# A change to a kernel

A Trainium2 kernel in raw Bass. Each change is traced through the code before it is run; then its result is given, and at the end why.

## The inputs

From the reference program:

~~~python
D_MODEL = 1024
BATCH = 1
SEQ = 128
DEPTH = 2
DEC_BATCH = 1
DEC_SEQ = 512
PAST_LEN = 128
GRID_W = 64
HEAD_DIM = 64
NA_HEADS = 4
NA_WIN_ROWS = 8
NA_WIN_COLS = 16
NA_QCOLS = 16
NA_KCOLS = 32
POOL_GROUPS = 4
POOL_GW = 64
POOL_WINDOWS = (2, 4, 8, 16)
MLA_HEADS = 4
MLA_Q_RANK = 256
MLA_KV_RANK = 128
MLA_NOPE = 64
MLA_ROPE = 32
MLA_V = 64
SWA_HEADS = 4
SWA_KV_HEADS = 2
SWA_WINDOW = 128
SWA_BLOCK = 128
D_FF = 4 * D_MODEL
Q_BLOCK = 128
ROPE_THETA = 10000.0
EPS = 1e-6
NEG = -1e30
IN_SIZES = (NA_HEADS * HEAD_DIM, NA_HEADS * HEAD_DIM, NA_HEADS * HEAD_DIM,
            POOL_GROUPS * POOL_GW,
            MLA_Q_RANK, MLA_KV_RANK, MLA_ROPE,
            SWA_HEADS * HEAD_DIM, SWA_KV_HEADS * HEAD_DIM, SWA_KV_HEADS * HEAD_DIM)
IN_COLS = sum(IN_SIZES)
MIX_WIDTH = NA_HEADS * HEAD_DIM + POOL_GROUPS * POOL_GW + MLA_HEADS * MLA_V + SWA_HEADS * HEAD_DIM
kernel_name = 'hybrid_dit_parallel_heads_step'
~~~

The reference program's inputs, by name, type and shape:

~~~text
x_prompt: float32 [1, 128, 1024]
x_sample: float32 [1, 512, 1024]
cache_na_k: float32 [1, 2, 128, 4, 64]
cache_na_v: float32 [1, 2, 128, 4, 64]
cache_mla_ckv: float32 [1, 2, 128, 128]
cache_mla_kpe: float32 [1, 2, 128, 32]
cache_swa_k: float32 [1, 2, 128, 2, 64]
cache_swa_v: float32 [1, 2, 128, 2, 64]
c: float32 [1, 1024]
c_ctx: float32 [1024]
norm1: float32 [2, 1024]
norm2: float32 [2, 1024]
w_ada: float32 [2, 1024, 6144]
b_ada: float32 [2, 6144]
w_in: float32 [2, 1024, 1952]
w_out: float32 [2, 1024, 1024]
na_q_norm: float32 [2, 64]
na_k_norm: float32 [2, 64]
na_rpb: float32 [2, 4, 15, 31]
pool_w: float32 [2, 4, 64, 64]
pool_scale: float32 [2, 256]
mla_q_a_norm: float32 [2, 256]
mla_w_uq: float32 [2, 256, 384]
mla_kv_norm: float32 [2, 128]
mla_w_ukv: float32 [2, 128, 512]
mla_q_norm: float32 [2, 96]
mla_k_norm: float32 [2, 96]
swa_q_norm: float32 [2, 64]
swa_k_norm: float32 [2, 64]
swa_sink: float32 [2, 4]
mlp_w1: float32 [2, 1024, 4096]
mlp_w2: float32 [2, 4096, 1024]
~~~

## The kernel

This version passes the check below. Parts that the changes do not touch are left out, as marked.

~~~python
from contextlib import ExitStack
import numpy as np
import concourse.bass as bass
from concourse import mybir
ALU = mybir.AluOpType
ACT = mybir.ActivationFunctionType
AX_X = mybir.AxisListType.X
F32 = mybir.dt.float32
F32R = mybir.dt.float32r
P = 128
D = 1024
KC = D // P
DEPTH = 2
CTX, LAT, PAST = 128, 512, 128
NTOK = CTX + LAT
NT = NTOK // P
# ... lines 17 to 19 left out
ROWS = LAT // GRID_W
HD = 64
D_FF = 4 * D
EPS = 1e-6
# ... lines 24 to 27 left out
EDGE = P + REACH
KV_RANK, Q_RANK, NOPE, ROPE, DV = 128, 256, 64, 32, 64
# ... lines 30 to 40 stand in the diff
ADA_GROUPS = (2, 0, 3, 1)
OWN, OVER_MIX, FIRST, ROOM = 2, 2, 6, 10
# ... lines 43 to 55 left out
def ada_before(u):
    return [v for v in range(u) if ada_place(v) == ada_place(u)]
# ... lines 58 to 64 stand in the diff
         "mla_q_norm": 96, "mla_k_norm": 96, "mla_kv_norm": 128, "swa_sink": 4}
GAIN_AT = dict(zip(GAINS, np.cumsum([0, *GAINS.values()])[:-1].tolist()))
NGAIN = sum(GAINS.values())
# ... lines 68 to 74 stand in the diff
            for j in range(2):
                out += [(l, "w1", g + 1, j)] * (g + 1 < GROUPS) + [(l, "w2", g, j)]
# ... lines 77 to 89 left out
def psum_steps():
    proj, trans, acc = [], [], []
    trans += [("x", c, "dve") for c in range(2)] + [("vec", l, "act") for l in range(DEPTH)]
# ... lines 93 to 99 stand in the diff
        trans += [(l, n, h, "act") for n in ("naq", "nak", "swq") for h in range(2)] + [(l, "swk", 0, "act")]
        acc += [(l, "win", c, "act") for c in range(2)] + [(l, "mix", c, "dve") for c in range(2)]
# ... lines 102 to 114 left out
        self.at = {s[:-1]: i for i, s in enumerate(steps)}
# ... lines 116 to 120 left out
        self.eng, self.own, self.count = eng, own, {}
    def __call__(self, ins, sem=None):
        sem = self.own if sem is None else sem
# ... lines 124 to 127 left out
def hybrid_kernel(nc, a, o):
    units = weight_units()
    proj, trans, acc = psum_steps()
    proj_at = {s: i for i, s in enumerate(proj)}
# ... lines 132 to 135 left out
        before = sum(2 if p[1] == "C" else 1 for p in pairs[:i])
# ... lines 137 to 139 left out
    def at(name, off, shape, dt=F32):
        size = int(np.prod(shape[1:]))
        assert off + size <= room, (name, off + size, room)
        return nc.alloc_sbuf_tensor_at(name, shape, dt, offset=base + 4 * off)
# ... lines 144 to 152 left out
    w_hi = sb("w_hi", [P, 2, WU], F32R)
    w_lo = sb("w_lo", [P, 2, WU], F32R)
# ... lines 155 to 162 left out
    gains = sb("gains", [P, NGAIN])
# ... lines 164 to 169 left out
    vcol = sb("vcol", [P, DEPTH, NVEC])
# ... lines 171 to 173 left out
    cexp = sb("cexp", [P, 16])
    hstat = sb("hstat", [P, 24])
# ... lines 176 to 183 left out
    A0 = top[0]
    x_in = at("x_in", A0, [P, NT, D])
    vec_in = at("vec_in", A0 + NT * D, [P, DEPTH, P])
# ... lines 187 to 211 left out
    c_v = at("c_v", A0 + 5632, [P, NT + 1, 256])
    T0 = A0 + 7168
    cq_st = at("cq_st", T0, [P, NT, Q_RANK])
    ckv_st = at("ckv_st", T0 + 8480, [P, NT, KV_RANK + ROPE])
    q_st = at("q_st", T0, [P, NT, 4 * QK])
    k_st = at("k_st", T0 + 2080, [P, NT + 1, 4, QK])
    cqT_hi = at("cqT_hi", T0 + 4384, [P, 2, NTOK], F32R)
# ... lines 219 to 231 stand in the diff
    a_k = at("a_k", A0 + 2560, [P, 2, NTOK + PAST])
    a_v = at("a_v", A0 + 4096, [P, NCB, 2, 256])
# ... lines 234 to 237 left out
    d_v = at("d_v", A0 + 11520, [P, NT + 1, P])
    T1 = A0 + 12288
# ... lines 240 to 246 stand in the diff
    pool_band = at("pool_band", T1 + 2560, [P, 4, 2, EDGE])
    H_HI, H_LO = KC * NTOK, 2 * KC * NTOK
# ... lines 249 to 255 stand in the diff
        ps = ctx.enter_context(nc.psum_tensor("ps", [P, 4096], F32))
        rpb_pad = nc.dram_tensor("rpb_pad", (DEPTH, 60, 64), F32).ap()
        nav_rows = nc.dram_tensor("nav_rows", (DEPTH, LAT, 256), F32).ap()
        def sem(name):
            return ctx.enter_context(nc.semaphore(name))
        x_in_dma, vec_dma, const_dma, gain_dma = sem("x_in_dma"), sem("vec_dma"), sem("const_dma"), sem("gain_dma")
        cache_dma, pool_w_dma = sem("cache_dma"), sem("pool_w_dma")
        w_dma = [sem("w_dma0"), sem("w_dma1")]
# ... lines 264 to 269 left out
        out_st0, out_st1, out_ckv = sem("out_st0"), sem("out_st1"), sem("out_ckv")
        out_y = sem("out_y")
        consts_set = sem("consts_set")
# ... lines 273 to 278 stand in the diff
        w_hi_ready, p_read, t_act, m_act = sem("w_hi_ready"), sem("p_read"), sem("t_act"), sem("m_act")
        cond_exp, ada_rows, sq_ready, sqrt_ready = sem("cond_exp"), sem("ada_rows"), sem("sq_ready"), sem("sqrt_ready")
        h_hi_ready, st_sq, st_sqrt, t_hi = sem("h_hi_ready"), sem("st_sq"), sem("st_sqrt"), sem("t_hi")
# ... lines 282 to 284 left out
        w_lo_ready, t_dve, m_dve, y_read = sem("w_lo_ready"), sem("t_dve"), sem("m_dve"), sem("y_read")
        cond_ready, ada_reduced, tok_ready = sem("cond_ready"), sem("ada_reduced"), sem("tok_ready")
# ... lines 287 to 289 left out
        h_lo_ready, st_mean, st_normed = sem("h_lo_ready"), sem("st_mean"), sem("st_normed")
# ... lines 291 to 297 left out
        def bank(b, n=512):
            return ps[:, 512 * b:512 * b + n]
# ... lines 300 to 304 left out
        def trans_view(i, width):
            b = 2 if i % 2 == 0 else 6
            if trans[i][0] == "out":
                b = 2 * (i % 2)
            return ps[:, 512 * b:512 * b + width]
# ... lines 310 to 324 left out
        def nav_tile(l, b, j):
# ... lines 326 to 332 stand in the diff
            return 1 if is_plain(n) else NBLK.get(units[n][1], 1)
        def splits(n, b=None):
            return sum(blocks_of(m) for m in range(n)) + (blocks_of(n) if b is None else b + 1)
# ... lines 336 to 384 left out
        def wait_unit_done(eng, n):
            u = units[n]
            l, kind = u[0], u[1]
            if kind in ("w1", "w2"):
                g, j = u[2], u[3]
                if kind == "w1":
                    eng.wait_ge(plain_done, 2 * PLAIN * l + 2 * j + 2)
                else:
                    eng.wait_ge(y_done, (l * GROUPS + g) * KC + 4 * j + 4)
            elif kind == "wo":
# ... lines 395 to 410 stand in the diff
                return k_st[:, :, :, :].rearrange("p t h w -> p (t h) w")
            b = {"naq": 0, "nak": 1, "nav": 0, "swq": 1, "swkv": 0}[n]
            if n == "swkv":
# ... lines 414 to 423 stand in the diff
                return sq_k[:, :].rearrange("p (g w) -> p g w", w=NOPE)
# ... lines 425 to 456 left out
        def wait_ada(eng, u):
            eng.wait_ge(ada_dma[ada_place(u)], 16 * (len(ada_before(u)) + 1))
# ... lines 459 to 465 stand in the diff
        ONE_BANK = [(("turn", k // 5), None) if k % 5 == 4 else (None, ("unit", k - k // 5)) for k in range(20)]
# ... lines 467 to 489 left out
        def build_table(do, eng, b, sem):
# ... lines 491 to 494 left out
            do(eng.tensor_tensor(a_table[b][:, :, :, :], bias, mask.broadcast_to([P, 4, 8, KCOLS]), ALU.add), sem)
# ... lines 496 to 503 stand in the diff
                if n >= 2:
                    sp.wait_ge(w_lo_ready, splits(n - 2))
                u = units[n]
                l, kind = u[0], u[1]
                dst = w_raw[:, n % 2, :]
                if kind == "up":
                    sp.dma_start(dst[:, 0:768].rearrange("p (k c) -> p k c", k=2),
                                 a["mla_w_uq"][l].rearrange("(k p) c -> p k c", p=P)).then_inc(w_dma[n % 2], 16)
                    sp.dma_start(dst[:, 768:1280], a["mla_w_ukv"][l]).then_inc(w_dma[n % 2], 16)
                    return
                if kind == "w2":
                    g, j = u[2], u[3]
                    src = a["mlp_w2"][l, 512 * g:512 * g + 512, 512 * j:512 * j + 512]
                    sp.dma_start(dst.rearrange("p (k c) -> p k c", k=GC),
                                 src.rearrange("(k p) c -> p k c", p=P)).then_inc(w_dma[n % 2], 16)
                    return
                if kind == "wo":
                    src = a["w_out"][l, :, UW * u[2]:UW * u[2] + UW]
                    dst = dst.rearrange("p (k c) -> p k c", k=KC)
                    sp.dma_start(dst[:, 0:6, :], src[0:768].rearrange("(k p) c -> p k c", p=P)).then_inc(w_dma[n % 2], 16)
                    for h in range(2):
                        r = 768 + P * h
# ... lines 526 to 531 stand in the diff
                else:
                    src = a["w_in"][l, :, COLS[kind]:COLS[kind] + unit_width(n) // KC]
                sp.dma_start(dst[:, 0:unit_width(n)].rearrange("p (k c) -> p k c", k=KC),
                             src.rearrange("(k p) c -> p k c", p=P)).then_inc(w_dma[n % 2], 16)
# ... lines 536 to 542 left out
            def load_adas(first, ks):
                for k in ks:
# ... lines 545 to 554 stand in the diff
            sp.wait_ge(t_done, trans_ix.at[("x", KC - 1)] + 1)
# ... lines 556 to 562 left out
            for l in range(DEPTH):
# ... lines 564 to 573 left out
                for name, w in GAINS.items():
                    sp.dma_start(gains[:, GAIN_AT[name]:GAIN_AT[name] + w],
                                 a[name][l].unsqueeze(0).broadcast_to([P, w])).then_inc(gain_dma, 16)
# ... lines 577 to 581 left out
                for g in range(4):
# ... lines 583 to 592 stand in the diff
                sp.dma_start(a_vx[:, 1, :], a["cache_na_v"][0, l].rearrange("t h d -> t (h d)")).then_inc(ad_cache_dma, 16)
                sp.dma_start(d_v[:, NT, :], a["cache_swa_v"][0, l].rearrange("t h d -> t (h d)")).then_inc(ad_cache_dma, 16)
                sp.wait_ge(rpb_dma, 32 * DEPTH)
                for r in range(ROWS):
                    src = bass.AP(rpb_pad.tensor, offset=(60 * l + 4 * r) * 64, ap=[[1, QC], [64, 32], [1, 48]])
# ... lines 598 to 679 left out
        def _(act):
            do = Linked(act, act_chain)
            def copy(out, in_, sem=None, scale=None):
                if scale is None:
                    do(nc.scalar.activation(out, in_, ACT.Copy), sem)
                else:
                    do(nc.scalar.activation(out, in_, ACT.Copy, scale=scale), sem)
            def split_hi(n):
                if n >= len(units):
                    return
                act.wait_ge(w_dma[n % 2], dma_count(n))
                if n >= 2:
                    wait_unit_done(act, n - 2)
                w = unit_width(n)
                copy(w_hi[:, n % 2, 0:w], w_raw[:, n % 2, 0:w], w_hi_ready)
# ... lines 695 to 709 left out
            def ada_ticks(first, ks):
                for k in ks:
                    ada_tick(first, k)
# ... lines 713 to 725 left out
            def first_norm(l):
                if l:
                    load_sqrt()
                    for c in range(KC):
                        act.wait_ge(y_read, (l * GROUPS - 1) * KC + c + 1)
# ... lines 731 to 736 stand in the diff
                    root_x(0)
# ... lines 738 to 740 left out
                    split_hi(0)
# ... lines 742 to 749 stand in the diff
                else:
                    parts = (("b11", 0, 0, CTX, 0), ("b11", 1, CTX, HALF, CTX), ("b12", 1, 0, HALF, HALF))
                for k, (name, m, s, e, at0) in enumerate(parts):
                    do(nc.scalar.activation(x_of("raw", name)[:, c // 2, s:e], xT[:, c, at0:at0 + e - s], ACT.Copy,
                                            scale=acol[:, c, m:m + 1]), x_scaled if k != 1 else None)
# ... lines 755 to 773 left out
            def evacuate(l, n, t, dst, src_cols):
                i = proj_at[(l, n, t)]
                act.wait_ge(p_done, i + 1)
# ... lines 777 to 793 stand in the diff
            def root(l, n):
                act.wait_ge(st_mean, norm_at(l, n) + 1)
                do(nc.scalar.activation(hstat[:, :], hstat[:, :], ACT.Sqrt), st_sqrt)
            def turn(l, n, part):
# ... lines 798 to 806 stand in the diff
                    copy(c_k[0:QK, part, :], trans_view(i, NTOK + PAST)[0:QK], t_act, scale=gcol[0:QK, 1:2])
                elif n == "naq":
                    v = trans_view(i, NTOK)
                    copy(a_q[:, part, 0:CTX], v[:, 0:CTX])
                    copy(a_q[:, part, CTX:NTOK].rearrange("p (b r c) -> p r b c", b=NCB, r=ROWS),
                         v[:, CTX:NTOK].rearrange("p (r b c) -> p r b c", r=ROWS, b=NCB), t_act)
                elif n == "swq":
                    v = trans_view(i, NTOK)
                    r = 64 * part
                    copy(d_q[r:r + 64, 0, :], v[0:64])
                    copy(d_q[r:r + 64, 1, :], v[64:128], t_act)
                elif n == "nak":
                    copy(a_k[:, part, :], trans_view(i, NTOK + PAST), t_act)
                else:
                    copy(d_k[:, :], trans_view(i, NTOK + PAST), t_act)
            def attention(l, kind_list, behind_exps={}):
# ... lines 823 to 855 left out
                for j in range(len(todo) + lag + 1):
# ... lines 857 to 866 left out
                    if kind_list == "AD" and j < len(todo):
# ... lines 868 to 873 stand in the diff
            for l in range(DEPTH):
# ... lines 875 to 881 stand in the diff
            for l in range(DEPTH):
                U = 45 * l
                late = 48 * l + 16
                first_norm(l)
                def unit(n, name, dst, cols, root_of=None, tiles=NT, split=True, first=0):
                    if split:
                        split_hi(U + n + 1)
                    for t in range(first, tiles):
# ... lines 890 to 917 stand in the diff
                def naq(first, tiles):
                    unit(3, "naq", lambda t: st[:, 0, t, :], 256, first=first, tiles=tiles, split=False)
# ... lines 920 to 1043 left out
        def _(dve):
            do = Linked(dve, dve_chain)
            V = nc.vector
            def f32(ap):
                return ap.bitcast(F32)
            def split_lo(n):
                if n >= len(units):
                    return
                dve.wait_ge(w_hi_ready, splits(n))
                w = unit_width(n)
                do(V.tensor_tensor(w_lo[:, n % 2, 0:w], w_raw[:, n % 2, 0:w], f32(w_hi[:, n % 2, 0:w]),
                                   ALU.subtract), w_lo_ready)
# ... lines 1056 to 1078 left out
            def ada_ticks(first, ks):
                for k in ks:
                    ada_tick(first, k)
# ... lines 1082 to 1136 left out
            def h_of(l):
# ... lines 1138 to 1147 left out
                for c in range(KC):
                    if c == 2:
                        ada_ticks(48 * l, turn_slice(l, 1))
# ... lines 1151 to 1156 stand in the diff
                        ada_ticks(48 * l, turn_slice(l, 3))
                    if c in H_DVE:
# ... lines 1159 to 1164 left out
                        lo(c - 2)
# ... lines 1166 to 1173 stand in the diff
                hs = hstat[:, 0:g]
                if n == "swkv":
                    hs = hs.rearrange("p (t h) -> p t h", h=2)
                do(V.tensor_reduce(hs, sq_of(n), AX_X, ALU.add))
                do(V.tensor_scalar(hstat[:, :], hstat[:, :], 1.0 / w, EPS, ALU.mult, ALU.add), st_mean)
                dve.wait_ge(st_sqrt, norm_at(l, n) + 1)
                do(V.reciprocal(hstat[:, :], hstat[:, :]))
                shape = list(x.shape)
                do(V.tensor_tensor(x, x, hs.unsqueeze(len(shape) - 1).broadcast_to(shape), ALU.mult))
# ... lines 1183 to 1189 stand in the diff
                if n == "swq":
# ... lines 1191 to 1209 left out
            def rope_tables():
                for tab, name in ((rope_q, "mla_q_norm"), (rope_k, "mla_k_norm")):
                    row = gain_row(name).broadcast_to([P, 4, ROPE])
                    do(V.tensor_tensor(tab[:, 0], rope_c[:, 0], row, ALU.mult))
# ... lines 1214 to 1222 stand in the diff
                do(V.tensor_tensor(k_rope[:, 0], kpe[:, 1:NT], rope_k[:, 0], ALU.mult))
# ... lines 1224 to 1245 left out
            def norm_q(l, beside_root):
# ... lines 1247 to 1253 stand in the diff
                x = st_of("q")
                do(V.tensor_tensor(x[:, :, NOPE:QK], q_rope[:, :, :, :].rearrange("p t h w -> p (t h) w"),
                                   hs.unsqueeze(2).broadcast_to([P, 20, ROPE]), ALU.mult))
                dve.wait_ge(out_ckv, 32 * (l + 1))
                do(V.tensor_tensor(x[:, :, 0:NOPE], x[:, :, 0:NOPE], hs.unsqueeze(2).broadcast_to([P, 20, NOPE]), ALU.mult),
                   st_normed)
            def norm_k(l):
                dve.wait_ge(st_sq, norm_at(l, "k") + 1)
# ... lines 1262 to 1265 left out
                dve.wait_ge(st_sqrt, norm_at(l, "k") + 1)
# ... lines 1267 to 1269 left out
            def turn(l, n, part):
# ... lines 1271 to 1281 stand in the diff
                def maximum_c(i, pair, h):
# ... lines 1283 to 1337 left out
            def add_gated(d, gate, b, sem):
# ... lines 1339 to 1342 left out
                do(V.scalar_tensor_tensor(x, lat_part, gate[:, 1:2], x, ALU.mult, ALU.add), sem)
# ... lines 1344 to 1349 left out
            dve.wait_ge(cond_exp, 1)
            dve.wait_ge(consts_set, 1)
# ... lines 1352 to 1358 stand in the diff
            do(V.memset(hstat[:, :], 1.0))
            for l in range(DEPTH):
# ... lines 1361 to 1365 left out
                invert(2 * l)
# ... lines 1367 to 1396 stand in the diff
                split_lo(U + 5)
# ... lines 1398 to 1562 left out
        def _(pe):
# ... lines 1564 to 1643 left out
            def ada_ticks(first, ks):
                for k in ks:
                    ada_tick(first, k)
# ... lines 1647 to 1668 left out
            def first_norm(l):
                wait_read(trans_ix, did["t"] - 1, t_act, t_dve)
                wait_read(trans_ix, did["t"] - 2, t_act, t_dve)
                if l:
# ... lines 1673 to 1676 left out
                    ada_ticks(48 * l, range(4, 7))
# ... lines 1678 to 1717 stand in the diff
                for t in tiles:
                    i = proj_at[(l, name, t)]
                    assert i == did["p"]
                    if i >= 2:
                        pe.wait_ge(p_read, i - 1)
                    tok = slice(P * t, P * t + P)
                    if name == "uq":
                        w = [x[:, s, 0:768].rearrange("p (k c) -> p k c", k=2) for x in (w_hi, w_lo)]
                        x, cols, kk = (cqT_hi[:, :, tok], cqT_lo[:, :, tok]), 4 * QK, 2
                    elif name == "ukv":
                        w = [x[:, s, 768:1280].rearrange("p (k c) -> p k c", k=1) for x in (w_hi, w_lo)]
                        x = [y[:, tok].unsqueeze(1) for y in (ckvT_hi, ckvT_lo)]
                        cols, kk = 512, 1
                    else:
                        w = [x[:, s, 0:unit_width(n)].rearrange("p (k c) -> p k c", k=KC) for x in (w_hi, w_lo)]
                        x, cols, kk = (h_hi[:, :, tok], h_lo[:, :, tok]), unit_width(n) // KC, KC
                    for k in range(kk) if half is None else range(4 * half, 4 * half + 4):
                        for q, (p, r) in enumerate(((0, 0), (1, 0), (0, 1))):
                            last = M.matmul(bank(proj_bank(i))[:, 0:cols], x[p][:, k, :], w[r][:, k, :],
                                            start=k == 0 and q == 0, stop=k == kk - 1 and q == 2)
                    if half == 0:
                        continue
                    last.then_inc(p_done, 1)
                    did["p"] += 1
# ... lines 1742 to 1780 left out
                def turn(i, pair):
                    pe.wait_ge(p_normed, i + 1)
                    if i > todo[0][0]:
                        pe.wait_ge(pt_ready, i)
                    for h in range(2):
                        for j in range(keys_of(pair[0], pair[1])):
                            c = 2048 + 512 * h + P * j if j < 4 else 3072 + P * h
                            last = M.transpose(ps[:, c:c + P], probs(i, pair)[:, h, P * j:P * j + P], ident[:, :])
                    last.then_inc(turned, 1)
# ... lines 1790 to 1822 left out
            def turn_result(c):
                pe.wait_ge(y_read, KC * (DEPTH * GROUPS - 1) + c + 1)
                transpose_step(("out", c), [(xT[:, c, P * t:P * t + P], P * t) for t in range(NT)])
            pe.wait_ge(consts_set, 1)
            pe.wait_ge(x_in_dma, 32)
# ... lines 1828 to 1834 stand in the diff
            for l in range(DEPTH):
                U = 45 * l
                if l:
# ... lines 1838 to 1863 stand in the diff
                    transpose_step((l, "k", h), [(k_st[:, t, h, :], P * t) for t in range(NT + 1)])
                pe.wait_ge(st_normed, norm_at(l, "q") + 1)
                q_head(0)
                q_head(1)
                project(l, U + 3, "naq", range(1))
                q_head(2)
                q_head(3)
                pe.wait_ge(st_normed, norm_at(l, "k") + 1)
                for h in range(4):
                    k_head(h)
                pe.wait_ge(ada_reduced, 12 * l + 8)
# ... lines 1875 to 2073 left out
        for half in range(2):
# ... lines 2075 to 2117 left out
~~~

## The check

Each version is built for the chip and then run in the instruction-level simulator with its race detector on. The run must end, and the outputs must be finite and agree with the reference within bounds. A version can fail by a data race, a semaphore race, a deadlock, NaN or inf, wrong values, a read of memory that it has not written, or a refusal by the build. The simulator fills memory that was never written with NaN and refuses most reads of bytes that still belong to an earlier tile.

## Change 1, to the kernel above

~~~diff
--- before.py
+++ after.py
@@ -30,11 +30,12 @@
 QK = NOPE + ROPE
 SCALE = HD ** -0.5
 SCALE_C = QK ** -0.5
-COLS = {"naq": 0, "nak": 256, "nav": 512, "pool": 768, "cq": 1024, "ckv": 1280, "swq": 1440, "swkv": 1696}
+COLS = {"naq": 0, "nak": 256, "nav": 512, "pool": 768, "cq": 1024, "swq": 1440, "swkv": 1696}
 KPE = 1408
 UW = 256
 WU = KC * UW
 CKV_W = 160
+MLA_W = 256 + CKV_W
 GROUPS = 8
 GC = D_FF // P // GROUPS
 AR, AC = 4, 256
@@ -58,7 +59,7 @@
 CQ_BANKS = (4, 5, 0, 6, 7)
 NCB, QC, KCOLS = 4, 16, 32
 KEY_START = [min(max(min(max(QC * b - 8, 0), GRID_W - 16), 0), GRID_W - KCOLS) for b in range(NCB)]
-R_ADA, R_N1, R_N2, R_PS, R_C, NVEC = 0, 48, 56, 64, 66, 82
+R_ADA, R_N1, R_N2, R_PS, R_C, R_QA, R_KV, NVEC = 0, 48, 56, 64, 66, 82, 84, 85
 SHIFT1, SCALE1, GATE1, SHIFT2, SCALE2, GATE2 = (8 * i for i in range(6))
 H_DVE = (0, 1, 4, 6)
 GAINS = {"na_q_norm": 64, "na_k_norm": 64, "swa_q_norm": 64, "swa_k_norm": 64, "mla_q_a_norm": 256,
@@ -68,7 +69,8 @@
 def weight_units():
     out = []
     for l in range(DEPTH):
-        out += [(l, n) for n in ("cq", "ckv", "up", "naq", "nak", "nav", "swq", "swkv", "pool")]
+        out += [(l, "cq", half) for half in range(2)]
+        out += [(l, n) for n in ("up", "naq", "nak", "nav", "swq", "swkv", "pool")]
         out += [(l, "wo", j) for j in range(D // UW)]
         out += [(l, "w1", 0, j) for j in range(2)]
         for g in range(GROUPS):
@@ -93,7 +95,7 @@
     trans += [("x", c, "dve") for c in range(2, KC)]
     for l in range(DEPTH):
         acc += [(l, "sum1", "dve")] * (l > 0) + [(l, "rstd", "act")]
-        for n in ("cq", "ckv", "uq", "ukv", "naq", "nak", "nav", "swq", "swkv", "pool"):
+        for n in ("cq", "uq", "ukv", "naq", "nak", "nav", "swq", "swkv", "pool"):
             proj += [(l, n, t) for t in range(NT + (n == "ukv"))]
         trans += [(l, "cq", 0, "dve"), (l, "cq", 1, "dve"), (l, "ckv", 0, "dve")]
         trans += [(l, n, h, "act") for n in ("q", "k") for h in range(4)]
@@ -219,13 +221,16 @@
     cqT_lo = at("cqT_lo", T0 + 5664, [P, 2, NTOK], F32R)
     ckvT_hi = at("ckvT_hi", T0 + 6944, [P, NTOK + PAST], F32R)
     ckvT_lo = at("ckvT_lo", T0 + 7712, [P, NTOK + PAST], F32R)
+    kv_out = at("kv_out", T0 + 9280, [P, KV_RANK])
     sq_cq = at("sq_cq", T0 + 2080, [P, NT, Q_RANK])
+    sq_ckv = at("sq_ckv", T0 + 3360, [P, NT, KV_RANK + ROPE])
     sq_up = at("sq_up", T0 + 4384, [P, NT * 4 * QK])
     sq_k = at("sq_k", T0 + 6304, [P, (NT + 1) * 4 * NOPE])
     R0 = A0 + 2560
     q_rope, q_rope_sin = at("q_rope", R0, [P, NT, 4, ROPE]), at("q_rope_sin", R0 + 640, [P, 4, 4, ROPE])
     rope_q, rope_k = at("rope_q", R0 + 1152, [P, 2, 4, ROPE]), at("rope_k", R0 + 1408, [P, 2, 4, ROPE])
     k_rope, kpe_stat = at("k_rope", R0 + 1664, [P, 2, 4, ROPE]), at("kpe_stat", R0 + 1920, [P, 8])
+    kv_scale, eps_q = at("kv_scale", R0 + 1928, [P, 8]), at("eps_q", R0 + 1936, [P, 8])
     pr_c = at("pr_c", T0, [P, 2, 2, NT * P])
     pt_c = at("pt_c", T0 + 2560, [P, 2, 2, NT * P])
     a_q = at("a_q", A0, [P, 2, NTOK])
@@ -240,7 +245,7 @@
     st = at("st", T1, [P, 2, NT, 256])
     sq_st = at("sq_st", T1 + 2560, [P, NT, 256])
     rope_tmp_q = at("rope_tmp_q", A0 + 8192, [P, 2, 4, 4, HD])
-    rope_tmp_k = [at("rope_tmp_k0", T1 + 3904, [P, 4, 2, HD]), at("rope_tmp_k1", A0 + 10752, [P, 4, 2, HD])]
+    rope_tmp_k = [at("rope_tmp_k0", T1 + 3896, [P, 4, 2, HD]), at("rope_tmp_k1", A0 + 10752, [P, 4, 2, HD])]
     pr_a = [at(f"pr_a{i}", off, [P, 2, 512]) for i, off in enumerate((T1, T1 + 1024, A0 + 1280))]
     pt_a = at("pt_a", T1 + 2048, [P, 2, 2, 512])
     pool_u = at("pool_u", A0 + 1280, [P, NT, 256])
@@ -249,7 +254,7 @@
     pool_d = [at("pool_d0", H_HI + 4 * NTOK, [P, NTOK]), at("pool_d1", H_HI + 5 * NTOK, [P, NTOK])]
     a_table = [at(f"a_table{i}", h + c * NTOK, [P, 4, 8, KCOLS])
                for i, (h, c) in enumerate(((H_LO, 6), (H_HI, 6), (H_LO, 4), (H_HI, 4)))]
-    ada_row = at("ada_row", A0 + 16704, [P, 512])
+    ada_row = at("ada_row", A0 + 16696, [P, 512])
     y_out = at("y_out", A0, [P, NT, D])
     ctx = ExitStack()
     with ctx:
@@ -273,6 +278,7 @@
         pool_chain = sem("pool_chain")
         dv_ready = sem("dv_ready")
         t_done, p_done, m_done, y_done = sem("t_done"), sem("p_done"), sem("m_done"), sem("y_done")
+        cq_half, ckv_read = sem("cq_half"), sem("ckv_read")
         ada_used, ada_turned = sem("ada_used"), sem("ada_turned")
         scored, turned, pv_done = sem("scored"), sem("turned"), sem("pv_done")
         act_chain = sem("act_chain")
@@ -326,7 +332,7 @@
             return bass.AP(nav_rows.tensor, offset=(l * LAT + 4 * j * GRID_W + KEY_START[b]) * 256,
                            ap=[[GRID_W * 256, 4], [256, 32], [1, 256]])
         def unit_width(n):
-            return {"up": 1280, "ckv": KC * CKV_W}.get(units[n][1], WU)
+            return {"up": 1280, "cq": KC // 2 * MLA_W}.get(units[n][1], WU)
         def is_plain(n):
             return units[n][1] == "w1" and units[n][2] == 0
         def blocks_of(n):
@@ -395,16 +401,14 @@
                 eng.wait_ge(m_done, acc_ix.at[(l, "wo", 2 * u[2] + 1)] + 1)
             elif kind == "up":
                 eng.wait_ge(p_done, proj_at[(l, "ukv", NT)] + 1)
+            elif kind == "cq" and u[2] == 0:
+                eng.wait_ge(cq_half, l + 1)
             else:
                 eng.wait_ge(p_done, proj_at[(l, kind, NT - 1)] + 1)
-        NORMS = ("cq", "ckv", "q", "k", "naq", "nak", "swq", "swkv")
+        NORMS = ("ckv", "q", "k", "naq", "nak", "swq", "swkv")
         def norm_at(l, n):
             return l * len(NORMS) + NORMS.index(n)
         def st_of(n):
-            if n == "cq":
-                return cq_st[:, :, :]
-            if n == "ckv":
-                return ckv_st[:, :, 0:KV_RANK]
             if n == "q":
                 return q_st[:, :, :].rearrange("p t (h w) -> p (t h) w", w=QK)
             if n == "k":
@@ -414,10 +418,6 @@
                 return st[:, b, :, 0:128].rearrange("p t (h w) -> p t h w", w=HD)
             return st[:, b, :, :].rearrange("p t (h w) -> p (t h) w", w=HD)
         def sq_of(n):
-            if n == "cq":
-                return sq_cq[:, :, :]
-            if n == "ckv":
-                return sq_cq[:, :, 0:KV_RANK]
             if n == "q":
                 return sq_up[:, :].rearrange("p (g w) -> p g w", w=QK)
             if n == "k":
@@ -459,7 +459,7 @@
         IN_ATTENTION, EARLY = 20, 2
         LAG = {"C": 2, "AD": 3}
         def late_ticks(l, stage):
-            cuts = (0, 0, 4, 8, 14, 18)
+            cuts = (0, 0, 2, 4, 6, 10, 18)
             return range(cuts[stage], cuts[stage + 1])
         TWO_BANKS = [(("turn", (k - 5) // 4) if k >= 5 and k % 4 == 1 else None, ("unit", k) if k < 16 else None)
                      for k in range(18)]
@@ -496,8 +496,6 @@
         block = ctx.enter_context(nc.Block())
         @block.sync
         def _(sp):
-            def row(ap, n):
-                return ap.rearrange("(r c) -> r c", r=n)
             def load_weights(n):
                 if n >= len(units):
                     return
@@ -526,6 +524,12 @@
                         sp.dma_start(dst[HD * h:HD * h + HD, 6:8, :], src[r:r + P].rearrange("(k p) c -> p k c", p=HD))\
                           .then_inc(w_dma[n % 2], 16)
                     return
+                if kind == "cq":
+                    k = D // 2 * u[2]
+                    src = a["w_in"][l, k:k + D // 2, COLS["cq"]:COLS["cq"] + MLA_W]
+                    sp.dma_start(dst[:, 0:unit_width(n)].rearrange("p (k c) -> p k c", k=KC // 2),
+                                 src.rearrange("(k p) c -> p k c", p=P)).then_inc(w_dma[n % 2], 16)
+                    return
                 if kind == "w1":
                     c = 512 * u[2] + UW * u[3]
                     src = a["mlp_w1"][l, :, c:c + UW]
@@ -545,10 +549,6 @@
                     load_ada(first + k)
             sp.dma_start(x_in[:, 0, :], a["x_prompt"][0]).then_inc(x_in_dma, 16)
             sp.dma_start(x_in[:, 1:NT, :], a["x_sample"][0].rearrange("(t p) d -> p t d", p=P)).then_inc(x_in_dma, 16)
-            for l in range(DEPTH):
-                for r, src, n in ((R_ADA, a["b_ada"][l], 48), (R_N1, a["norm1"][l], 8), (R_N2, a["norm2"][l], 8),
-                                  (R_PS, a["pool_scale"][l], 2), (R_C, a["c_ctx"], 8), (R_C + 8, a["c"][0], 8)):
-                    sp.dma_start(vec_in[r:r + n, l, :], row(src, n)).then_inc(vec_dma, 16)
             load_adas(0, range(8))
             load_weights(0)
             load_adas(0, range(8, AFTER_X))
@@ -583,10 +583,11 @@
                     q = 64 * (g % 2)
                     sp.dma_start(pool_w[q:q + 64, g // 2, q:q + 64], a["pool_w"][l, g]).then_inc(pool_w_dma, 16)
                 load_weights(U + 2)
-                load_adas(48 * l + 16, range(8))
+                load_adas(48 * l + 16, range(6))
                 load_weights(U + 3)
+                load_adas(48 * l + 16, range(6, 12))
                 load_weights(U + 4)
-                load_adas(48 * l + 16, range(8, 16))
+                load_adas(48 * l + 16, range(12, 16))
                 for n in (5, 6):
                     load_weights(U + n)
                 sp.wait_ge(pv_done, pair_at[(l, "C", 3, 1)] + 1)
@@ -731,6 +732,7 @@
                         square_x(2 * l, c)
                     ada_ticks(48 * l, range(5))
                     root_x(2 * l)
+                    split_hi(45 * l + 1)
                     take_rstd(l)
                     ada_ticks(48 * l, range(5, 10))
                 else:
@@ -742,8 +744,11 @@
                 h_halves(2 * l, range(1))
                 ada_ticks(48 * l, range(10, 15))
                 h_halves(2 * l, range(1, 4))
+                if l == 0:
+                    split_hi(1)
                 ada_ticks(48 * l, range(15, 20))
                 h_halves(2 * l, range(4, KC))
+                split_hi(45 * l + 2)
             def scale_halves(l, c):
                 if c % 2:
                     parts = (("b22", 1, 0, HALF, HALF), ("b21", 0, 0, CTX, 0), ("b21", 1, CTX, HALF, CTX))
@@ -777,17 +782,21 @@
                 src = bank(proj_bank(i))
                 if n == "ukv":
                     v = src.rearrange("p (h c) -> p h c", h=4)
-                    copy(k_st[:, t, :, 0:NOPE], v[:, :, 0:NOPE])
-                    copy(c_v[:, t, :].rearrange("p (h d) -> p h d", h=4), v[:, :, NOPE:NOPE + DV], p_read)
+                    s = kv_scale[:, t:t + 1] if t < NT else None
+                    copy(k_st[:, t, :, 0:NOPE], v[:, :, 0:NOPE], scale=s)
+                    copy(c_v[:, t, :].rearrange("p (h d) -> p h d", h=4), v[:, :, NOPE:NOPE + DV], p_read, scale=s)
                 else:
                     copy(dst, src[:, 0:src_cols], p_read)
             def square(l, n):
                 i = norm_at(l, n)
                 if i and n != "k":
                     act.wait_ge(st_mean, i)
+                if n == "ckv":
+                    act.wait_ge(ckv_read, NT * (l + 1))
+                    do(nc.scalar.activation(sq_ckv[:, :, :], ckv_st[:, :, :], ACT.Square))
+                    do(nc.scalar.activation(sq_cq[:, :, :], cq_st[:, :, :], ACT.Square), st_sq)
+                    return
                 out, x = sq_of(n), st_of(n)
-                if n == "ckv":
-                    out, x = sq_cq[:, :, 0:KV_RANK + ROPE], ckv_st[:, :, :]
                 if n == "k":
                     x = k_st[:, :, :, 0:NOPE].rearrange("p t h w -> p (t h) w")
                 do(nc.scalar.activation(out, x, ACT.Square), st_sq)
@@ -798,9 +807,11 @@
                 i = trans_ix.at[(l, n, part)]
                 act.wait_ge(t_done, i + 1)
                 if n == "cq":
-                    copy(cqT_hi[:, part, :], trans_view(i, NTOK), t_hi)
+                    copy(cqT_hi[:, part, :], trans_view(i, NTOK), t_hi, scale=vcol[:, l, R_QA + part:R_QA + part + 1])
                 elif n == "ckv":
-                    copy(ckvT_hi[:, :], trans_view(i, NTOK + PAST), t_hi)
+                    v = trans_view(i, NTOK + PAST)
+                    copy(ckvT_hi[:, 0:NTOK], v[:, 0:NTOK], scale=vcol[:, l, R_KV:R_KV + 1])
+                    copy(ckvT_hi[:, NTOK:NTOK + PAST], v[:, NTOK:NTOK + PAST], t_hi)
                 elif n == "q":
                     copy(c_q[0:QK, part, :], trans_view(i, NTOK)[0:QK], t_act, scale=gcol[0:QK, 0:1])
                 elif n == "k":
@@ -868,6 +879,13 @@
                         exps(*todo[j])
             def square_tokens(t):
                 do(nc.scalar.activation(x_sq[:, :], x_in[:, t, :], ACT.Square, accum_out=tok_rstd[:, t:t + 1]), x_squared)
+            def row(ap, n):
+                return ap.rearrange("(r c) -> r c", r=n)
+            for l in range(DEPTH):
+                for r, src, n in ((R_ADA, a["b_ada"][l], 48), (R_N1, a["norm1"][l], 8), (R_N2, a["norm2"][l], 8),
+                                  (R_PS, a["pool_scale"][l], 2), (R_C, a["c_ctx"], 8), (R_C + 8, a["c"][0], 8),
+                                  (R_QA, a["mla_q_a_norm"][l], 2), (R_KV, a["mla_kv_norm"][l], 1)):
+                    act.dma_start(vec_in[r:r + n, l, :], row(src, n)).then_inc(vec_dma, 16)
             act.wait_ge(x_in_dma, 32)
             square_tokens(0)
             square_tokens(1)
@@ -875,7 +893,7 @@
                 i = trans_ix.at[("vec", l)]
                 act.wait_ge(t_done, i + 1)
                 copy(vcol[:, l, :], trans_view(i, NVEC), t_act)
-            do(nc.scalar.activation(cexp[:, :], vcol[:, 0, R_C:NVEC], ACT.Exp, scale=-1.0), cond_exp)
+            do(nc.scalar.activation(cexp[:, :], vcol[:, 0, R_C:R_C + 16], ACT.Exp, scale=-1.0), cond_exp)
             for t in range(2, NT):
                 square_tokens(t)
             load_sqrt()
@@ -890,28 +908,27 @@
                         evacuate(l, name, t, dst(t), cols)
                         if t == 1 and root_of:
                             root(l, root_of)
-                unit(0, "cq", lambda t: cq_st[:, t, :], 256)
-                square(l, "cq")
+                unit(0, "cq", lambda t: cq_st[:, t, :], 256, split=False)
                 ada_ticks(late, late_ticks(l, 1))
-                unit(1, "ckv", lambda t: ckv_st[:, t, :], 160, "cq")
-                square(l, "ckv")
                 turn(l, "cq", 0)
                 turn(l, "cq", 1)
-                split_hi(U + 3)
+                ada_ticks(late, late_ticks(l, 2))
+                turn(l, "ckv", 0)
+                square(l, "ckv")
+                ada_ticks(late, late_ticks(l, 3))
+                unit(2, "uq", lambda t: q_st[:, t, :], 4 * QK, tiles=2, split=False)
                 root(l, "ckv")
-                ada_ticks(late, late_ticks(l, 2))
-                unit(2, "uq", lambda t: q_st[:, t, :], 4 * QK, tiles=3, split=False)
+                unit(2, "uq", lambda t: q_st[:, t, :], 4 * QK, first=2, split=False)
+                square(l, "q")
+                ada_ticks(late, late_ticks(l, 4))
                 act.wait_ge(st_normed, norm_at(l, "ckv") + 1)
-                act.dma_start(o["mla_ckv_new"][0, l], ckv_st[:, 0, 0:KV_RANK]).then_inc(out_ckv, 16)
+                unit(2, "ukv", lambda t: None, 0, None, NT + 1, split=False)
+                act.dma_start(o["mla_ckv_new"][0, l], kv_out[:, :]).then_inc(out_ckv, 16)
                 act.dma_start(o["mla_kpe_new"][0, l], ckv_st[:, 0, KV_RANK:KV_RANK + ROPE]).then_inc(out_ckv, 16)
-                turn(l, "ckv", 0)
-                unit(2, "uq", lambda t: q_st[:, t, :], 4 * QK, first=3, split=False)
-                unit(2, "ukv", lambda t: None, 0, None, NT + 1, split=False)
-                square(l, "q")
-                ada_ticks(late, late_ticks(l, 3))
                 square(l, "k")
                 root(l, "q")
-                ada_ticks(late, late_ticks(l, 4))
+                split_hi(U + 3)
+                ada_ticks(late, late_ticks(l, 5))
                 split_hi(U + 4)
                 act.wait_ge(gcol_dma, 32 * (l + 1))
                 act.wait_ge(rpb_dma, 32 * DEPTH)
@@ -1151,6 +1168,8 @@
                         if l == 0:
                             split_lo(0)
                     if c == 4:
+                        if l == 0:
+                            split_lo(1)
                         ada_ticks(48 * l, turn_slice(l, 2))
                         scales(nrm, 4, 4)
                     if c == 6:
@@ -1166,8 +1185,7 @@
                 lo(KC - 2)
                 lo(KC - 1)
             def norm(l, n):
-                gain, w, g = {"cq": ("mla_q_a_norm", 256, 5), "ckv": ("mla_kv_norm", 128, 5),
-                              "naq": ("na_q_norm", HD, 20), "nak": ("na_k_norm", HD, 20),
+                gain, w, g = {"naq": ("na_q_norm", HD, 20), "nak": ("na_k_norm", HD, 20),
                               "swq": ("swa_q_norm", HD, 20), "swkv": ("swa_k_norm", HD, 10)}[n]
                 x = st_of(n)
                 dve.wait_ge(st_sq, norm_at(l, n) + 1)
@@ -1183,7 +1201,7 @@
                 row = gains[:, GAIN_AT[gain]:GAIN_AT[gain] + w]
                 for _ in shape[1:-1]:
                     row = row.unsqueeze(1)
-                last = n in ("cq", "ckv", "naq", "nak")
+                last = n in ("naq", "nak")
                 do(V.tensor_tensor(x, x, row.broadcast_to(shape), ALU.mult), st_normed if last else None)
                 if last:
                     return
@@ -1214,9 +1232,24 @@
                     for s in range(2):
                         do(V.tensor_tensor(turned_halves(tab[:, 1], s), turned_halves(rope_c[:, 1], s),
                                            turned_halves(row, 1 - s), ALU.mult))
+            def norm_latents(l):
+                dve.wait_ge(st_sq, norm_at(l, "ckv") + 1)
+                do(V.tensor_reduce(hstat[:, 0:NT], sq_ckv[:, :, 0:KV_RANK], AX_X, ALU.add))
+                do(V.tensor_scalar(hstat[:, :], hstat[:, :], 1.0 / KV_RANK, EPS, ALU.mult, ALU.add), st_mean)
+                do(V.tensor_reduce(kpe_stat[:, 0:NT], sq_ckv[:, :, KV_RANK:KV_RANK + ROPE], AX_X, ALU.add))
+                do(V.tensor_reduce(eps_q[:, 0:NT], sq_cq[:, :, :], AX_X, ALU.add))
+                do(V.tensor_scalar(eps_q[:, 0:NT], eps_q[:, 0:NT], EPS / Q_RANK, EPS * EPS, ALU.mult, ALU.add))
+                dve.wait_ge(st_sqrt, norm_at(l, "ckv") + 1)
+                do(V.reciprocal(kv_scale[:, 0:NT], hstat[:, 0:NT]))
+                row = gains[:, GAIN_AT["mla_kv_norm"]:GAIN_AT["mla_kv_norm"] + KV_RANK]
+                do(V.scalar_tensor_tensor(kv_out[:, :], ckv_st[:, 0, 0:KV_RANK], kv_scale[:, 0:1], row, ALU.mult, ALU.mult),
+                   st_normed)
+            def take_ckv(l):
+                for t in range(NT):
+                    dve.wait_ge(p_done, proj_at[(l, "cq", t)] + 1)
+                    do(V.tensor_copy(ckv_st[:, t, :], bank(CQ_BANKS[t])[:, UW:MLA_W]), ckv_read)
             def rope_of_k():
                 kpe, old = ckv_st[:, :, KV_RANK:KV_RANK + ROPE], cache_in[:, 128:160].unsqueeze(1)
-                do(V.tensor_reduce(kpe_stat[:, 0:NT], sq_cq[:, :, KV_RANK:KV_RANK + ROPE], AX_X, ALU.add))
                 do(V.tensor_tensor(k_rope[:, 0, 0:1, :], old, old, ALU.mult))
                 do(V.tensor_reduce(kpe_stat[:, NT:NT + 1], k_rope[:, 0, 0:1, :], AX_X, ALU.add))
                 do(V.tensor_scalar(kpe_stat[:, 0:NT + 1], kpe_stat[:, 0:NT + 1], 1.0 / QK, EPS, ALU.mult, ALU.add))
@@ -1247,7 +1280,9 @@
                 dve.wait_ge(st_sq, norm_at(l, "q") + 1)
                 hs = hstat[:, 0:20]
                 do(V.tensor_reduce(hs, sq_of("q"), AX_X, ALU.add))
-                do(V.tensor_scalar(hstat[:, :], hstat[:, :], 1.0 / QK, EPS, ALU.mult, ALU.add), st_mean)
+                each = hs.rearrange("p (t h) -> p t h", h=4)
+                do(V.scalar_tensor_tensor(each, each, 1.0 / QK, eps_q[:, 0:NT].unsqueeze(2).broadcast_to([P, NT, 4]),
+                                          ALU.mult, ALU.add), st_mean)
                 beside_root()
                 dve.wait_ge(st_sqrt, norm_at(l, "q") + 1)
                 do(V.reciprocal(hstat[:, :], hstat[:, :]))
@@ -1271,11 +1306,14 @@
                 i = trans_ix.at[(l, n, part)]
                 dve.wait_ge(t_hi, 3 * l + {"cq": 0, "ckv": 2}[n] + part + 1)
                 if n == "cq":
-                    do(V.tensor_tensor(cqT_lo[:, part, :], trans_view(i, NTOK), f32(cqT_hi[:, part, :]),
-                                       ALU.subtract), t_dve)
+                    do(V.scalar_tensor_tensor(cqT_lo[:, part, :], trans_view(i, NTOK), vcol[:, l, R_QA + part:R_QA + part + 1],
+                                              f32(cqT_hi[:, part, :]), ALU.mult, ALU.subtract), t_dve)
                 else:
-                    do(V.tensor_tensor(ckvT_lo[:, :], trans_view(i, NTOK + PAST), f32(ckvT_hi[:, :]),
-                                       ALU.subtract), t_dve)
+                    v = trans_view(i, NTOK + PAST)
+                    do(V.scalar_tensor_tensor(ckvT_lo[:, 0:NTOK], v[:, 0:NTOK], vcol[:, l, R_KV:R_KV + 1],
+                                              f32(ckvT_hi[:, 0:NTOK]), ALU.mult, ALU.subtract))
+                    do(V.tensor_tensor(ckvT_lo[:, NTOK:NTOK + PAST], v[:, NTOK:NTOK + PAST],
+                                       f32(ckvT_hi[:, NTOK:NTOK + PAST]), ALU.subtract), t_dve)
             def attention(l, kind_list):
                 lag = LAG[kind_list]
                 todo = [(pair_at[(l, *p)], p) for kind in kind_list for p in attention_pairs(kind)]
@@ -1352,7 +1390,7 @@
             do(V.tensor_scalar(cexp[:, :], cexp[:, :], 1.0, None, ALU.add))
             do(V.reciprocal(cexp[:, :], cexp[:, :]))
             do(V.tensor_tensor(cond[:, :, 0:2].rearrange("p k m -> p m k"),
-                               vcol[:, 0, R_C:NVEC].rearrange("p (m k) -> p m k", m=2),
+                               vcol[:, 0, R_C:R_C + 16].rearrange("p (m k) -> p m k", m=2),
                                cexp[:, :].rearrange("p (m k) -> p m k", m=2), ALU.mult), cond_ready)
             for c in range(4, KC):
                 take_x(c)
@@ -1367,30 +1405,32 @@
                 if l == 0:
                     ada_ticks(0, range(5))
                     scales(0, 0, 4)
+                else:
+                    split_lo(U + 1)
                 late = 48 * l + 16
                 h_of(l)
+                split_lo(U + 2)
+                take_ckv(l)
                 dve.wait_ge(const_dma, 64)
                 dve.wait_ge(gain_dma, 16 * len(GAINS) * (l + 1))
                 dve.wait_ge(cache_dma, 64 * (l + 1))
-                split_lo(U + 1)
-                split_lo(U + 2)
                 ada_ticks(late, late_ticks(l, 1))
-                norm(l, "cq")
                 rope_tables()
                 turn(l, "cq", 0)
                 turn(l, "cq", 1)
-                norm(l, "ckv")
                 ada_ticks(late, late_ticks(l, 2))
+                turn(l, "ckv", 0)
+                ada_ticks(late, late_ticks(l, 3))
+                norm_latents(l)
                 rope_of_k()
-                turn(l, "ckv", 0)
                 place_rope_of_k()
                 rope_of_q(l, 0, 3)
                 rope_of_q(l, 3, NT)
+                norm_q(l, lambda: ada_ticks(late, late_ticks(l, 4)))
                 split_lo(U + 3)
-                ada_ticks(late, late_ticks(l, 3)[0:2])
-                norm_q(l, lambda: ada_ticks(late, late_ticks(l, 3)[2:]))
+                ada_ticks(late, late_ticks(l, 5)[0:4])
                 norm_k(l)
-                ada_ticks(late, late_ticks(l, 4))
+                ada_ticks(late, late_ticks(l, 5)[4:])
                 split_lo(U + 4)
                 attention(l, "C")
                 norm(l, "naq")
@@ -1678,40 +1718,43 @@
                     pe.wait_ge(y_read, did["y"])
                     spread_rstd(l)
                     ada_ticks(48 * l, range(7, 16))
-                    project_cq(l, 45 * l, range(1))
+                    project_cq(l, range(1))
                     ada_ticks(48 * l, range(16, 19))
-                    project_cq(l, 45 * l, range(1, 2))
+                    project_cq(l, range(1, 2))
                     ada_ticks(48 * l, range(19, 20))
-                    project_cq(l, 45 * l, range(2, KC))
+                    project_cq(l, range(2, KC))
                 else:
                     ada_ticks(0, range(4))
                     spread_rstd(0)
                     ada_ticks(0, range(4, 15))
-                    project_cq(0, 0, range(2))
+                    project_cq(0, range(1))
                     ada_ticks(0, range(15, 19))
-                    project_cq(0, 0, range(2, 3))
+                    project_cq(0, range(1, 2))
                     ada_ticks(0, range(19, 20))
-                    project_cq(0, 0, range(3, KC))
-            def project_cq(l, n, ks):
-                s = n % 2
-                pe.wait_ge(w_lo_ready, splits(n))
-                w = [x[:, s, :].rearrange("p (k c) -> p k c", k=KC) for x in (w_hi, w_lo)]
+                    project_cq(0, range(2, KC))
+            def project_cq(l, ks):
                 if ks[0] == 0:
                     if did["p"]:
                         pe.wait_ge(p_read, did["p"])
                     wait_read(acc_ix, acc_ix.at[(l, "rstd")], m_act, m_dve)
                     if l:
                         wait_read(acc_ix, acc_ix.at[(l, "sum1")], m_act, m_dve)
+                half = KC // 2
                 for k in ks:
+                    n = 45 * l + k // half
+                    pe.wait_ge(w_lo_ready, splits(n))
+                    w = [x[:, n % 2, 0:half * MLA_W].rearrange("p (k c) -> p k c", k=half) for x in (w_hi, w_lo)]
                     pe.wait_ge(h_lo_ready, l * KC + k + 1)
                     for t in range(NT):
                         tok = slice(P * t, P * t + P)
                         for q, (x, r) in enumerate(((h_hi, 0), (h_lo, 0), (h_hi, 1))):
-                            last = M.matmul(bank(CQ_BANKS[t])[:, 0:UW], x[:, k, tok], w[r][:, k, :],
+                            last = M.matmul(bank(CQ_BANKS[t])[:, 0:MLA_W], x[:, k, tok], w[r][:, k % half, :],
                                             start=k == 0 and q == 0, stop=k == KC - 1 and q == 2)
                         if k == KC - 1:
                             last.then_inc(p_done, 1)
                             did["p"] += 1
+                    if k == half - 1:
+                        last.then_inc(cq_half, 1)
             def project(l, n, name, tiles=range(NT), half=None):
                 s = n % 2
                 pe.wait_ge(w_lo_ready, splits(n))
@@ -1828,7 +1871,7 @@
             for c in range(KC):
                 transpose_step(("x", c), [(x_in[:, t, P * c:P * c + P], P * t) for t in range(NT)])
                 if c == 1:
-                    pe.wait_ge(vec_dma, 16 * 6 * DEPTH)
+                    pe.wait_ge(vec_dma, 16 * 8 * DEPTH)
                     for l in range(DEPTH):
                         transpose_step(("vec", l), [(vec_in[0:NVEC, l, :], 0)])
             pe.wait_ge(cond_ready, 1)
@@ -1838,26 +1881,25 @@
                     pe.wait_ge(u_read, 6 * SEVEN * l)
                 first_norm(l)
                 late = 48 * l + 16
-                project(l, U + 1, "ckv", range(1))
-                pe.wait_ge(p_read, proj_at[(l, "cq", NT - 1)] + 1)
+                pe.wait_ge(p_read, proj_at[(l, "cq", 1)] + 1)
+                pe.wait_ge(ckv_read, NT * l + 2)
                 pe.wait_ge(ada_reduced, 12 * l + 4)
                 ada_ticks(late, late_ticks(l, 1))
-                project(l, U + 1, "ckv", range(1, NT))
-                pe.wait_ge(st_normed, norm_at(l, "cq") + 1)
+                pe.wait_ge(p_read, proj_at[(l, "cq", NT - 1)] + 1)
+                pe.wait_ge(ckv_read, NT * (l + 1))
                 for c in range(2):
                     transpose_step((l, "cq", c), [(cq_st[:, t, P * c:P * c + P], P * t) for t in range(NT)])
                 ada_ticks(late, late_ticks(l, 2))
-                pe.wait_ge(t_dve, KC + 3 * l + 2)
-                project(l, U + 2, "uq", range(3))
-                pe.wait_ge(st_normed, norm_at(l, "ckv") + 1)
                 pe.wait_ge(cache_dma, 64 * (l + 1))
                 transpose_step((l, "ckv", 0), [(ckv_st[:, t, 0:P], P * t) for t in range(NT)]
                                + [(cache_in[:, 0:P], NTOK)])
-                project(l, U + 2, "uq", range(3, NT))
+                ada_ticks(late, late_ticks(l, 3))
+                pe.wait_ge(t_dve, KC + 3 * l + 2)
+                project(l, U + 2, "uq")
+                ada_ticks(late, late_ticks(l, 4))
                 pe.wait_ge(t_dve, KC + 3 * l + 3)
                 project(l, U + 2, "ukv", range(NT + 1))
-                ada_ticks(late, late_ticks(l, 3))
-                ada_ticks(late, late_ticks(l, 4))
+                ada_ticks(late, late_ticks(l, 5))
                 def q_head(h):
                     transpose_step((l, "q", h), [(q_st[:, t, QK * h:QK * h + QK], P * t) for t in range(NT)])
                 def k_head(h):
~~~

### Trace

1. Hunks, in order.
   - COLS loses ckv; MLA_W = 416. NVEC goes 82 to 85, with rows R_QA 82 and R_KV 84.
   - Units become `(l,"cq",0)`, `(l,"cq",1)`, "up", …; proj loses ckv.
   - New buffers: kv_out, sq_ckv, kv_scale, eps_q. rope_tmp_k0 and ada_row move down 8 floats.
   - New semaphores: cq_half, ckv_read. unit_width, wait_unit_done, NORMS, st_of and sq_of are altered.
   - late_ticks cuts change; SP's weight and ada loads are reordered; the vec loads move to ACT.
   - ACT: split_hi moves, scaled copies, square, unit order. DVE: norm_latents, take_ckv, norm_q's epsilon, turn. PE: project_cq over 416 columns, waits, order.

2. Units. Per layer, two cq halves plus seven others give 9, as before, so `U = 45 * l` holds. Width is 4*416 = 1664 against WU = 2048. Source columns 1024:1440 cover cq 256, ckv 128 and kpe 32, and stop where swq starts. Rows are 512*half, and PE uses `w[r][:, k % half, :]` with n = 45l + k//4: k=0 is unit 0 chunk 0, k=3 unit 0 chunk 3, k=4 unit 1 chunk 0, k=7 unit 1 chunk 3. A 416-column fp32 output is 1664 bytes, inside one 2 KiB bank.

3. Is the split order monotone? ACT makes 0, 1, 2 in layer 0, then U+3 and U+4; layer 1 makes 46 and 47. DVE follows with split_lo(1) at c == 4, then U+2. split_hi(2) waits for cq_half ≥ 1, raised by PE's k=3, t=4 matmul, which does not also carry p_done. ACT reaches it after every h_halves. DVE at c == 4 needs split_hi(1), which ACT issues after h_halves(1..3) and ticks 10..14; PE issues those ticks before `project_cq(0, range(1))`. No cycle shows. In layer 1, split_hi(46) needs unit 44 (a w2) finished, and ACT has already waited for y_read of the whole of layer 0.

4. SP. load_weights(U+3) waits for split_lo(U+1), and load_weights(U+4) for split_lo(U+2); both now precede take_ckv. Late units 6..9 fall in stage 4 and 10..15 in stage 5; the loads of 6..11 stand behind the first of those two waits, those of 12..15 behind both. The load_ada body and the place of load_weights(1) are left out.

5. Vectors. Rows 82:84 take `mla_q_a_norm` as [2,128] and row 84 takes `mla_kv_norm` as [1,128]. That is eight DMAs per layer, matching `16 * 8 * DEPTH`. After the transpose, vcol[:, l, 82+part] is the gain of feature 128*part+p, the layout cqT needs. Both old `R_C:NVEC` slices are now `R_C:R_C + 16`.

6. Space. Growth is small. rope_tmp_k0 spans A0+16184..16696, above sq_st's end at A0+16128, and ada_row starts at 16696. kv_out spans A0+16448..16576, just after ckv_st. It overlaps rope_tmp_k0, which DVE writes later; norm_q's `dve.wait_ge(out_ckv, 32 * (l + 1))` puts the output DMA first.

7. Do sq_cq (T0+2080..3360) and sq_ckv (T0+3360..4160) collide with k_st (T0+2080..4384)? ACT writes k_st in ukv after `st_normed, norm_at(l, "ckv") + 1`. That increment ends norm_latents, whose three reductions come earlier in the DVE chain. DVE's own k_st writes follow. Separate.

8. q_st lies over cq_st. ACT writes it after its own squares of cq_st, and after turn cq waited for PE's transposes. sq_up covers cqT; square q runs after uq's last p_done. sq_k covers ckvT; square k runs after ukv's last p_done. Ordered.

9. Norm counters. NORMS is seven long. square ckv waits st_mean ≥ 7l, square q ≥ 7l+1. root ckv waits for DVE, which needs t_hi of turn ckv and st_sq, both earlier on ACT. ACT takes uq tiles 0 and 1 first, and PE's stage 3 is already issued. DVE's norm_q runs stage 4 beside the root; ACT's stage 4 follows square q, so neither holds the other. DVE then waits for root q, which follows ukv and square k, and ukv needs stage 4, turn ckv and the `st_normed` of ckv, all earlier on DVE. Stage 5's ticks 14..17 stand after norm_k on DVE and before split_hi(U+4) on ACT; the tick bodies are left out.

10. Arithmetic. With m the mean square of cq, exact q is raw q divided by sqrt(m+EPS), so the epsilon beside raw q's mean square is EPS*m + EPS². eps_q is sum*EPS/256 + EPS²; equal. For ckv, the gain enters at the transpose and 1/rms at evacuation per token; the cache columns get neither, as `t < NT` and the split copy say. kv_out is ckv * kv_scale * gain. hstat's unused columns stay finite from the memset to 1.0.

11. Operands. The scalar_tensor_tensor in turn has one PSUM tensor, a [P,1] pointer and an SBUF tensor, and writes SBUF. The Trainium skill's PSUM page allows one PSUM tensor input. kv_scale and eps_q sit in R0 and are consumed before turn k can overwrite that area.

12. PSUM. ACT reads `bank(CQ_BANKS[t])` columns 0:256 after p_done; DVE reads 256:416 of the same bank after the same p_done. What orders the two? `act.wait_ge(ckv_read, …)` comes only in square, and take_ckv has no p_read wait. Nothing orders them. They are two reads of disjoint bytes, so no value depends on their order; but the skill's PSUM page says ScalarE and VectorE reads of one bank and quadrant may collide on the chip. The check is a simulator with a race detector, and no printed line shows whether it counts a pair of reads.

13. Later writers of those banks: PE waits for both p_read and ckv_read (t=0,1 before stage 1, all five before the transposes). Bank 6, a trans bank, is free by then. uq and ukv alternate through p_read. proj_bank's body is left out.

14. Weighing. Counts, units, lifetimes and scaling agree, and no unordered access involving a write was found. The riskiest new access is the paired bank read of step 12: its release to PE is closed by `pe.wait_ge(ckv_read, NT * (l + 1))`, while the read against read stays open as a bank conflict. The forecast is a pass, with a bank conflict the likeliest failure.

Verdict before the run: it passes the check (chance of passing: 64 in 100).

### Result

The version failed with a data race.

~~~text
PsumBankConflict: PSUM bank conflict (core 0): Activation READ(ps) and the earlier DVE READ(ps) both use PSUM bank 4, partitions 0-31, and nothing orders them: the earlier instruction is DVE instruction #52 and engine Activation is only synchronized with DVE instructions through #50.
Prior Instruction I-5167 : DVE TensorCopy wait:S[p_done]>=1 out=[dt.float32@ckv_st_108_set:[[800, 128], [1, 160]]] in=[dt.float32@ps_set+2304:[[4096, 128], [1, 160]]]  update:S[ckv_read]++1
Current Instruction I-1027 : ACT Activation wait:S[p_done]>=1 out=[dt.float32@cq_st_107_set:[[1280, 128], [1, 256]]] in=[dt.float32@ps_set+2048:[[4096, 128], [1, 256]], 0, 1, 0] func=ActivationFunctionType.Copy  update:S[p_read]++1
~~~

## Trying a fix

Step 12 found this pair. I-5167 is `take_ckv` copying columns 256:416 of bank 4, I-1027 the ACT evacuation of columns 0:256; both wait only for `p_done` 1. One must follow the other; `p_read` already counts ACT's read, so DVE can wait for it.

~~~diff
--- before.py
+++ after.py
@@ -1247,5 +1247,5 @@
             def take_ckv(l):
                 for t in range(NT):
-                    dve.wait_ge(p_done, proj_at[(l, "cq", t)] + 1)
+                    dve.wait_ge(p_read, proj_at[(l, "cq", t)] + 1)
                     do(V.tensor_copy(ckv_st[:, t, :], bank(CQ_BANKS[t])[:, UW:MLA_W]), ckv_read)
             def rope_of_k():
~~~

`p_read` at that count means that ACT has read tile t, itself after its `p_done`, so every tile and both layers are ordered. No cycle is added: the cq evacuations precede `square`, ACT's first wait for `ckv_read`, and DVE already needs ACT's `split_hi` of U + 2. The tick bodies are left out, and the early stop may hide a later bank conflict, overlap or stall. Chance of passing: 72 in 100.

The patched version failed with a data race.

~~~text
PsumBankConflict: PSUM bank conflict (core 0): PE WRITE(ps) and the earlier DVE READ(ps) both use PSUM bank 4, partitions 0-31, and nothing orders them: the earlier instruction is DVE instruction #106 and engine PE is only synchronized with DVE instructions through #105. Two engines may not access one 2048-byte PSUM bank within the same 32-partition quadrant at the same time, reads included and whether or not their bytes overlap (here partitions 0-127 on DVE and 0-127 on PE): the bank is one single-ported RAM per partition and the hardware does not arbitrate. On trn2 the NEFF runs to completion and NRT reports TRAINIUM_NC_ERROR_TYPE_PSUM_COLLISION (NRT_EXEC_COMPLETED_WITH_ERR, code 1004), a colliding read can return corrupted data and a colliding Activation or DVE write is mostly dropped; measured for every pairing of a PE write, an Activation read or write and a DVE read or write in one block, clean across quadrants and across banks. Order the two with a semaphore wait, or put them on different banks. (neuron-cc's scheduler fences such pairs, in a pass concourse does not run; Tile s
~~~

### A second try, on top of the first

The run shows the first fault gone; another that it hid now shows. PE writes bank 4 unordered after DVE #106, known only through #105. By `TWO_BANKS` the third late turn is tick 13. The old cuts held it in stage 3, before the `st_normed` of q for which PE waits. The new cuts put it in stage 5, which DVE runs after `norm_q` and `split_lo(U + 3)`. PE's `project` of naq tile 0 waits for that split, likely #105, but not for the tick's read, likely #106; `ada_reduced` 12l + 8 comes only after the key heads. That naq 0 and this turn share bank 4 rests on left-out lines. PE needs the third late reduction, 12l + 4 + 3, before naq; waiting for the fourth could hold up `norm_k`'s partners.

~~~diff
--- before.py
+++ after.py
@@ -1908,4 +1908,5 @@
                 q_head(0)
                 q_head(1)
+                pe.wait_ge(ada_reduced, 12 * l + 7)
                 project(l, U + 3, "naq", range(1))
                 q_head(2)
~~~

PE's naq tile 0 now follows DVE's reduction of tick 13 in both layers. DVE reaches that tick before `norm_k`, and PE has issued all of stage 5 before the query heads, so no cycle is seen. The count rests on one reduction per turn, which the waits for 12l + 4 and 12l + 8 bear out. Bank and tick placement are inferred, and later conflicts may still be hidden. Chance of passing: 68 in 100.

The patched version passed the check.

The pass confirms both waits together; the second was not tested alone, and its sharing of bank 4 and the count of one reduction per turn rest on left-out lines. No chip run was made. They cure the faults: DVE's copy of a bank no longer overlaps ACT's, and naq tile 0 waits for the third late reduction. Running DVE's ticks 10 to 13 beside `norm_q`'s root might also restore the order; it was not tried.

## Why change 1 failed

The rule is on the Trainium skill's PSUM page: two engines may not access one bank and quadrant together, reads against reads and disjoint columns included. It reports that such readers mostly get wrong data, so on a chip the values copied out could be wrong whenever the two reads overlap. Before the change, cq and ckv were separate groups, and ACT alone drained each.

For the second fault the rule is the same, between a PE write and a DVE read: a wait does not cover what its engine does after the increment. The old cuts kept tick 13 inside DVE's `norm_q`, ahead of the increment for which PE waits. `late_ticks(l, 5)[0:4]` moved it behind, and PE's next count of reductions, 12l + 8, stands after naq's first tile. That this tile shares the bank rests on left-out lines.

The trace in hindsight. Step 12 found the pair, wrote "Nothing orders them", then set it aside because "no printed line shows whether it counts a pair of reads". That is true of the check's text, but the PSUM page, which step 12 cites, counts such a pair as a collision. "So no value depends on their order" is false on a chip: colliding readers mostly get wrong data.

Step 14 named the fault as the riskiest access and still forecast a pass. Its "no unordered access involving a write was found" also fell short. Step 9 placed ticks 14 to 17 but not 10 to 13, which had left the span that PE's wait for `st_normed` covers. The cuts and the place of `late_ticks(l, 5)[0:4]` were printed, so the lost order could be seen; the shared bank could not be read off with certainty.

Step 13's release of the cq banks to PE agrees with the printed waits, and no run contradicts it.

To carry over. When a change lets a second engine drain part of a PSUM bank, check that a semaphore wait orders the two engines' accesses, directly or through another engine, or that they lie in different banks or quadrants: disjoint columns and read-only access do not excuse two engines in one bank and quadrant. When it moves work past an increment, recheck every wait that used to cover that work.
